# A change to a kernel

A Trainium2 kernel in raw Bass. Each change is traced through the code before it is run; then its result is given, and at the end why.

## The inputs

From the reference program:

~~~python
D_MODEL = 1024
BATCH = 1
SEQ = 512
DEPTH = 2
N_EVEN = (DEPTH + 1) // 2
N_ODD = DEPTH // 2
D_PLE = 256
EPS = 1e-6
CONV_GROUPS = 8
CONV_GROUP_DIM = 64
CONV_DIM = CONV_GROUPS * CONV_GROUP_DIM
CONV_WIDTH = 3
GMLP_HEADS = 8
GMLP_HEAD_DIM = 64
GMLP_DIM = GMLP_HEADS * GMLP_HEAD_DIM
GMLP_CHUNK = 128
EVEN_IN = 3 * CONV_DIM + 2 * GMLP_DIM
EVEN_MIX = CONV_DIM + GMLP_DIM
MLA_HEADS = 8
MLA_NOPE = 64
MLA_ROPE = 32
MLA_V = 64
MLA_QK = MLA_NOPE + MLA_ROPE
Q_LORA = 384
KV_LORA = 256
ROPE_THETA = 10000.0
ATTN_BLOCK = 128
MLSTM_HEADS = 4
MLSTM_QK = 64
MLSTM_V = 128
MLSTM_CHUNK = 64
ODD_IN = Q_LORA + KV_LORA + MLA_ROPE + 2 * MLSTM_HEADS * MLSTM_QK + 2 * MLSTM_HEADS * MLSTM_V + 2 * MLSTM_HEADS
ODD_MIX = MLA_HEADS * MLA_V + MLSTM_HEADS * MLSTM_V
D_FF = -(-8 * D_MODEL // (3 * 256)) * 256
DEPTH_2 = 1
GLA_HEADS = 4
GLA_DK_HEAD = 64
GLA_DV_HEAD = 128
GLA_DK = GLA_HEADS * GLA_DK_HEAD
GLA_DV = GLA_HEADS * GLA_DV_HEAD
GLA_GATE_RANK = 16
GLA_GATE_TAU = 16.0
def setup_inputs(seed=0):
    out = dict(first_inputs(seed))
    for name, value in second_inputs(seed + 1).items():
        if name != "x":
            out[name + "_2"] = value
    return out
def setup_inputs(seed=0):
    import zlib
    import numpy as np
    out = dict(_drawn_inputs(seed))
    spreads = {}
    factors = {'g_ple': 3.712,
     'ev_g_v': 3.423,
     'od_g_qa': 8.0,
     'od_g_kva': 7.628,
     'od_g_q': 8.0,
     'od_g_k': 8.0,
     'od_g_mh': 17.177,
     'gla_b_gate_2': 4.566,
     'gla_norm_2': 29.222,
     'swa_sinks_2': 64.0,
     'ffn_conv_b_2': 24.192,
     'norm_mix_pre_2': 3.241,
     'norm_mix_post_2': 6.798,
     'norm_ffn_pre_2': 4.791,
     'norm_ffn_post_2': 7.002,
     'gla_w_gate_up_2': 2.787,
     'pool_scale_2': 8.0,
     'w_branch_swa_2': 3.461}
    for name, (base, spread) in spreads.items():
        noise = np.random.default_rng([zlib.crc32(name.encode()), seed]).standard_normal(out[name].shape)
        drawn = base * np.exp(spread * noise) if base else spread * noise
        out[name] = __import__('jax').numpy.asarray(drawn.astype(out[name].dtype))
    for name, factor in factors.items():
        out[name] = (out[name] * factor).astype(out[name].dtype)
    return out
~~~

## The kernel

This version passes the check below. Parts that the changes do not touch are left out, as marked.

~~~python
from contextlib import ExitStack
import concourse.bass as bass
from concourse import mybir
F32 = mybir.dt.float32
F32R = mybir.dt.float32r
I32 = mybir.dt.int32
BF16 = mybir.dt.bfloat16
U32 = mybir.dt.uint32
ALU = mybir.AluOpType
ACT = mybir.ActivationFunctionType
AX_X = mybir.AxisListType.X
P = 128
# ... lines 13 to 15 left out
DC = D // P
# ... lines 17 to 23 left out
HT = NT // 2
SLOT = 9 * P
DOWN = (8, 7, 7)
# ... lines 27 to 31 left out
STAGES = [
# ... lines 33 to 39 left out
    ("norm_mix1", 0, 0, 2),
# ... lines 41 to 43 left out
    ("mla", 4, 28, 70),
# ... lines 45 to 83 left out
    base = {}
    for name, units, outs, works in STAGES:
        base[name] = (u, g, m)
# ... lines 87 to 100 left out
class Steps:
    def __init__(self, eng, sem):
        self.eng, self.sem, self.n = eng, sem, 0
    def did(self, ins):
        ins.then_inc(self.sem, 1)
        self.n = self.n + 1
    def settle(self):
        self.eng.wait_ge(self.sem, self.n)
RSQRTS = {"norm_mix0": 1, "norm_ffn0": 3, "norm_ple0": 4, "norm_mix1": 5, "qk": 7, "hv": 8, "norm_ffn1": 9, "norm_ple1": 10,
# ... lines 110 to 114 left out
LEVELS = 8
# ... lines 116 to 126 left out
def ffn_units(up, down):
    order = [(part, 2 * j + b) for j in range(DC // 2) for part in range(len(DOWN)) for b in range(2)]
    return ([("out", up, i) for i in range(2 * FC)]
            + [("out" if part == len(DOWN) - 1 else "half", f"{down}_{part}", c) for part, c in order])
# ... lines 131 to 137 left out
UNITS = {
# ... lines 139 to 145 left out
    "mla": fm("w_mo", 4),
# ... lines 147 to 165 left out
GAINS = {"norm_mix0": "g_mix0", "norm_ffn0": "g_ffn0", "norm_ple0": "g_ple0", "norm_mix1": "g_mix1", "norm_ffn1": "g_ffn1",
         "norm_ple1": "g_ple1", "norm_mix2": "mix_pre", "norm_post": "mix_post", "norm_ffn2": "ffn_pre", "norm_last": "ffn_post"}
BEFORE = {"norm_ffn0": "even_out", "norm_ple0": "ffn0", "norm_mix1": "ple0", "norm_ffn1": "odd_out",
          "norm_ple1": "ffn1", "norm_mix2": "ple1", "norm_post": "block_out", "norm_last": "convffn"}
def gla_order():
    return ([("level", n, i) for n in range(LEVELS) for i in range(NT)]
            + [(part, 2 * c + r) for c in range(2) for part in ("far_a", "far_b") for r in range(2)]
            + [("o", i) for i in range(NT)] + [("sv", 0)])
def swa_order():
    order = []
    for n in range(SWA_STEPS + 2):
        if n < SWA_STEPS:
            order += [("scores", n, e) for e in range(2)]
        if 1 <= n <= SWA_STEPS:
            order += [("turned", n - 1, e) for e in range(2)]
        if n == 2:
            order += [("gla_y", head) for head in range(GLA_HEADS)]
        if n >= 2:
            order.append(("out", n - 2))
    return order
# ... lines 186 to 204 left out
def mla_outs():
    order = [("mo", 0)] + [("scores", part) for part in range(3)]
    for n in range(MLA_HEADS):
        if n + 1 < MLA_HEADS:
            order += [("scores", 3 * n + 3 + part) for part in range(3)]
        order += [("mo", c) for c, half in MO_HALVES.get(n, []) if half == 0]
    return order
def mla_order():
    order = [("q", 0), ("k", 0), ("q", 1), ("k", 1)]
    for n in range(MLA_HEADS):
        order += beside_head(n)
        if n in PAIR_AT:
            order += [("row", PAIR_AT[n]), ("pair", PAIR_AT[n])]
        if n + 2 < MLA_HEADS:
            order += [("q", n + 2), ("k", n + 2)]
        order += [("turned", 3 * n + part) for part in range(3)]
    return order + [("hy", h) for h in range(MLSTM_HEADS)] + [("row", 3), ("pair", 3)]
def build(nc, a, out):
    base, n_units = stage_bases()
    with ExitStack() as ctx:
# ... lines 225 to 282 left out
        SUMS = {"norm_mix0": region(A, T)[0], "norm_ffn0": region(Y_END, T)[0], "norm_ple0": tmp[:, 2, :], "norm_mix1": sums_ple,
# ... lines 284 to 339 left out
        gk, at = region(at, 2, T)
# ... lines 341 to 370 left out
        level_mask = sb("level_mask", [P, LEVELS - 1, P])
# ... lines 372 to 396 left out
        AG = {k: base["mla"][1] + i for i, k in enumerate(mla_outs())}
        AW = {k: base["mla"][2] + i for i, k in enumerate(mla_order())}
        N_TABLES = 6
        THIRD_TABLES = N_TABLES + 1
        N_MASKS = 1 + 3 * (LEVELS - 1)
# ... lines 402 to 414 left out
        tables_loaded = sem("tables_loaded")
# ... lines 416 to 421 left out
        hn_ready = sem("hn_ready")
# ... lines 423 to 456 left out
        masks_ready = sem("masks_ready")
# ... lines 458 to 481 left out
        w_high = sem("w_high")
# ... lines 483 to 534 left out
        def h_ready(eng, norm, c):
# ... lines 536 to 539 left out
            elif norm in ("norm_mix1", "norm_mix2"):
# ... lines 541 to 545 left out
        for name, units, _, _ in STAGES:
            g = base[name][1]
            for kind, array, i in UNITS.get(name, []):
# ... lines 549 to 560 left out
                if name == "mla":
# ... lines 562 to 633 left out
                for c in (0, 1, 5, 2, 3, 6, 4, 7):
                    sp.wait_ge(*((h_updated, DC + LAST_ON_POOL * i + c + 1) if c < LAST_ON_POOL else
                                 (h_ended, (DC - LAST_ON_POOL) * i + c - LAST_ON_POOL + 1)))
                    sp.dma_start(out[:, c, half], h[:, c, half]).then_inc(out_stored, 16)
            sp.wait_ge(turned_ready, 1)
            sp.wait_ge(out_stored, 16 * 2 * DC)
        @block.gpsimd
        def _(pool):
            def split(u, n, r=0):
                s = u % SLOTS
                pool.wait_ge(slot_loaded[s], 16 * r + loaded[u])
                hi = ring_high[:, s, 0:n]
                nc.gpsimd.tensor_tensor(hi, ring[:, s, 0:n], zero[:].to_broadcast([P, n]), ALU.add).then_inc(w_high, 1)
                pool.wait_ge(w_high, SLOTS * r + u + 1)
                nc.gpsimd.tensor_tensor(ring_low[:, s, 0:n], ring[:, s, 0:n], hi.bitcast(F32), ALU.subtract).then_inc(
                    split_ready[s], 1)
            def add_squares(stage):
                n = sums_of(stage)
                for c in range(1, DC):
                    pool.wait_ge(sq_ready, DC * norm_no[stage] + c + 1)
                    if c > 1:
                        pool.wait_ge(sums_made, n + c - 1)
                    nc.gpsimd.tensor_tensor(SUMS[stage], last_square(c), SUMS[stage], ALU.add).then_inc(sums_made, 1)
            def split_stage(name, skip=0):
                u0 = base[name][0]
                units = dict((s[0], s[1]) for s in STAGES)[name]
                u = u0 + skip
                while u < u0 + units:
                    if u - u0 == SLOTS and name == "convffn":
                        add_squares("norm_ffn2")
                    if u - u0 == SLOTS and units == FFN_UNITS:
                        with pool.Fori(1, 2 * FC // SLOTS) as r:
                            for j in range(SLOTS):
                                split(u0 + j, D, r=r)
                        u = u0 + 2 * FC
# ... lines 669 to 674 stand in the diff
            steps.did(nc.gpsimd.memset(ones[:], 1.0))
            steps.settle()
            steps.did(nc.gpsimd.affine_select(out=ident[:], in_=ident[:], compare_op=ALU.not_equal, fill=1.0, base=0,
                                              pattern=[[-1, P]], channel_multiplier=1))
            for half in range(2):
                pool.wait_ge(slot_loaded[0] if half else first_loaded, 16)
                cut = slice(512 * half, 512 * half + 512)
                hi = ring_high[:, 0, cut]
                nc.gpsimd.tensor_tensor(hi, ring[:, 0, cut], zero[:].to_broadcast([P, 512]), ALU.add).then_inc(*((w_high, 1) if half else (first_high, 1)))
                pool.wait_ge(*((w_high, 1) if half else (first_high, 1)))
                nc.gpsimd.tensor_tensor(ring_low[:, 0, cut], ring[:, 0, cut], hi.bitcast(F32), ALU.subtract).then_inc(
                    *((split_ready[0], 1) if half else (first_half, 1)))
            for u in range(1, SLOTS):
                split(u, D)
            pool.wait_ge(tables_loaded, 16 * N_TABLES)
            steps.did(nc.gpsimd.affine_select(out=ws, in_=ws, compare_op=ALU.is_ge, fill=0.0, base=0,
                                              pattern=[[0, 8], [1, P]], channel_multiplier=-1))
            split_stage("even_in", skip=SLOTS)
            for t in (ident_b, neg_after, neg_until, neg_before):
                steps.did(nc.gpsimd.memset(t[:], 0.0))
            steps.settle()
            for t, op, fill, at, step, mult in (
                (ident_b, ALU.not_equal, 1.0, 0, -1, 1), (neg_after, ALU.is_ge, NEG, 0, -1, 1), (neg_until, ALU.is_ge, NEG, -1, 1, -1),
                (neg_before, ALU.is_ge, NEG, 0, 1, -1),
            ):
                steps.did(nc.gpsimd.affine_select(out=t[:], in_=t[:], compare_op=op, fill=fill, base=at,
                                                  pattern=[[step, P]], channel_multiplier=mult))
            for j in range(16):
                last = nc.gpsimd.memset(inv_freq[:, j:j + 1], float(10000.0 ** (-j / 16)))
            last.then_inc(freq_ready, 1)
            for j in range(16):
                last = nc.gpsimd.memset(inv_count[:, j:j + 1], 1.0 / (j + 1))
# ... lines 707 to 725 stand in the diff
                        split(base[name][0] + u, D)
                    pool.wait_ge(rstd_ready, RSQRTS["hv"])
                    for t in range(NT):
                        v = hv[:, t, :].rearrange("p (a b) -> p a b", a=4)
                        nc.gpsimd.tensor_tensor(v, v, rstd[:, 4 * t:4 * t + 4].unsqueeze(2).to_broadcast([P, 4, P]), ALU.mult).then_inc(hv_ready, 1)
# ... lines 731 to 736 stand in the diff
                    v = tmp[:, c % 2, half]
                    nc.gpsimd.tensor_tensor(v, o_last[:, c, half], rstd_row[:, half], ALU.mult).then_inc(last_made, 1)
                    pool.wait_ge(last_made, (DC - LAST_ON_POOL) * i + c - LAST_ON_POOL + 1)
                    nc.gpsimd.tensor_tensor(h[:, c, half], v, h[:, c, half], ALU.add).then_inc(h_ended, 1)
        @block.tensor
        def _(pe):
            def norm_sum(stage):
                m = base[stage][2]
                apart = stage == "norm_post"
                pe.wait_ge(sums_made, sums_of(stage) + DC - 1 - apart)
                for t in range(NT):
                    mm = nc.tensor.matmul(work.bank(m)[:, t:t + 1], SUMS[stage][:, t * P:(t + 1) * P], ones[:, 0:1], start=(t == 0 or not apart),
                                          stop=not apart, skip_group_check=apart)
                if apart:
                    pe.wait_ge(sq_ready, DC * (norm_no[stage] + 1))
                    for t in range(NT):
                        mm = nc.tensor.matmul(work.bank(m)[:, t:t + 1], post_square[:, t * P:(t + 1) * P], ones[:, 0:1], start=False,
                                              stop=True, skip_group_check=True)
                mm.then_inc(work.full[m % BANKS], 1)
            def factor_row(stage):
                m = base[stage][2]
                pe.wait_ge(rstd_ready, RSQRTS[stage])
                if stage in hn_no:
                    wait_hn_chunk(pe, hn_no[stage], DC - 1)
                else:
                    work.wait_free(pe, m + 1)
                for t in range(NT):
                    mm = nc.tensor.transpose(work.bank(m + 1)[:, t * P:(t + 1) * P], rs_col[:, t:t + 1].to_broadcast([P, P]), ident[:])
                mm.then_inc(work.full[(m + 1) % BANKS], 1)
            def keep_busy(n, bank):
                for _ in range(n):
                    nc.tensor.matmul(bank[:].rearrange("p (c t) -> p c t", c=NT), ident_b[:], neg_before[:].unsqueeze(1).to_broadcast([P, NT, P]),
                                     start=True, stop=True)
            def product(o, w, x, start, stop):
                nc.tensor.matmul(o, w(0), x(0), start=start, stop=False)
                nc.tensor.matmul(o, w(0), x(1), start=False, stop=False)
                return nc.tensor.matmul(o, w(1), x(0), start=False, stop=stop)
            def weight(u, at, n=P):
                return lambda p: (ring_high, ring_low)[p][:, u % SLOTS, at:at + n]
            def hn_in(k, p):
                return hn[:, p, k, :]
            def in_order(k):
                pass
            def feature_out(u, g, x, order=range(DC), wait_x=in_order, more=0):
                wait_unit(pe, u, more)
                for i, k in enumerate(order):
                    wait_x(k)
                    mm = product(stream.bank(g)[:], weight(u, k * P), lambda p: x(k, p), i == 0, i == len(order) - 1)
                mm.then_inc(stream.full[g % BANKS], 1)
            def features(u, g, n, x=hn_in, order=range(DC)):
# ... lines 787 to 793 stand in the diff
                    if j == 0 and wait_high:
                        for i in range(n):
                            wait_unit(pe, u + i)
                            wait_high(k)
                            for p in range(2):
                                nc.tensor.matmul(stream.bank(g + i)[:], weight(u + i, k * P)(p), x(k, 0), start=(p == 0), stop=False)
                        wait_x(k)
# ... lines 801 to 807 stand in the diff
                        mm = product(stream.bank(g + i)[:], weight(u + i, k * P), lambda p: x(k, p), j == 0, j == DC - 1)
                        if j == DC - 1:
                            mm.then_inc(stream.full[(g + i) % BANKS], 1)
                    if j in after:
                        after[j]()
            def token_part(u, g, i, wait_x=in_order, between=None):
                for k in range(2):
                    if u + i == 0 and k == 0:
                        pe.wait_ge(first_half, 1)
                    else:
                        wait_unit(pe, u + i)
                    wait_x(2 * i + k)
                    for t in range(NT):
                        if i == 0 and k == 0:
                            stream.wait_free(pe, g + t)
                        mm = product(stream.bank(g + t)[:], lambda p: hn[:, p, 2 * i + k, t * P:(t + 1) * P],
                                     weight(u + i, k * 512, 512), i == 0 and k == 0, i == 3 and k == 1)
                        if i == 3 and k == 1:
                            mm.then_inc(stream.full[(g + t) % BANKS], 1)
                    if k == 0 and between:
                        between()
                if i < 3:
                    mm.then_inc(k_units, 1)
            def token_outs(u, g, wait_x=in_order, after={}, between={}):
                for i in range(4):
                    token_part(u, g, i, wait_x, between.get(i))
                    if i in after:
                        after[i]()
            def y_in(k, p):
                return y[:, p, k, :]
            def hn_wait(stage):
                return lambda k: wait_hn_chunk(pe, hn_no[stage], k)
            def high_wait(stage):
                return lambda k: pe.wait_ge(hn_high, DC * hn_no[stage] + k + 1)
            def even_in():
                u, g, m = base["even_in"]
                token_outs(u, g, hn_wait("norm_mix0"), {2: lambda: norm_sum("norm_mix0"), 3: lambda: factor_row("norm_mix0")})
                token_outs(u + 4, g + 4)
                features(u + 8, g + 8, 1)
                pe.wait_ge(consts_ready, 4)
                pe.wait_ge(v_ready, NT)
                pe.wait_ge(tables_loaded, 16 * N_TABLES)
# ... lines 850 to 859 left out
                features(u + 9, g + 9, 2)
# ... lines 861 to 867 left out
                features(u + 11, g + 11, 9)
            def even_out():
                u, g, _ = base["even_out"]
                order = [4, 5, 6, 7, 0, 1, 2, 3]
# ... lines 872 to 876 left out
                together(u, g, 2, y_in, wait_y, order)
                features(u + 2, g + 2, 6, y_in, order)
            def ffn(stage, norm_stage, ahead):
                u, g, _ = base[stage]
                together(u, g, ahead, hn_in, hn_wait(norm_stage), wait_high=high_wait(norm_stage))
# ... lines 882 to 886 left out
                else:
                    norm_sum(norm_stage)
                    features(u + 2, g + 2, 1)
                    factor_row(norm_stage)
                    features(u + 3, g + 3, 1)
                with pe.Fori(1, 2 * FC // 4) as i:
                    for j in range(4):
                        pe.wait_ge(stream.done[(g + j) % BANKS], i + (g + j) // BANKS)
                        feature_out(u + j, g + j, hn_in, more=i)
# ... lines 896 to 915 left out
            def last_pair(u, n):
                def part_of(b, part, i, between={}):
                    k0, half = sum(DOWN[:part]), HALVES[i]
                    for k in range(DOWN[part]):
                        mm = product(stream.bank(n + b - 2 * i)[:, half], weight(u + 2 * part + b, k * P), lambda p: act[:, p, k0 + k, half],
                                     k0 + k == 0, k0 + k == FC - 1)
                        if k in between:
                            between[k]()
# ... lines 924 to 944 left out
                    mm = nc.tensor.matmul(work.bank(m)[:, at + t:at + t + 1], SUMS["norm_last"][:, at + t * P:at + (t + 1) * P], ones[:, 0:1],
                                          start=True, stop=(i == 0))
                    if i:
                        if t == 0:
                            pe.wait_ge(sq_ready, DC * norm_no["norm_last"] + 10)
                        mm = nc.tensor.matmul(work.bank(m)[:, at + t:at + t + 1], tmp[:, 2, at + t * P:at + (t + 1) * P], ones[:, 0:1],
                                              start=False, stop=True)
                mm.then_inc(last_sum, 1)
            def last_factor_row(i):
                m = base["norm_last"][2] + 2 * i + 1
                pe.wait_ge(rstd_ready, RSQRTS["norm_last"] + i)
                for t in range(HT * i, HT * i + HT):
                    mm = nc.tensor.transpose(work.bank(m)[:, t * P:(t + 1) * P], rs_col[:, t:t + 1].to_broadcast([P, P]), ident[:])
                mm.then_inc(last_factors, 1)
            def ple(stage, norm_stage, layer):
                u, g, _ = base[stage]
                pe.wait_ge(p_split, layer + 1)
                for c in range(DC):
                    stream.wait_free(pe, g + c)
                    if c % 4 == 0:
                        wait_unit(pe, u + c // 4)
                    for k in range(2):
                        mm = product(stream.bank(g + c)[:], weight(u + c // 4, 256 * (c % 4) + k * P), lambda p: p_in[:, p, k, :],
                                     k == 0, k == 1)
                    mm.then_inc(stream.full[(g + c) % BANKS], 1)
                norm_sum(norm_stage)
                stream.wait_free(pe, g + DC)
                feature_out(u + 2, g + DC, hn_in, wait_x=hn_wait(norm_stage))
                factor_row(norm_stage)
                features(u + 3, g + DC + 1, DC - 2)
                n = g + 2 * DC - 1
                stream.wait_free(pe, n)
                wait_unit(pe, u + DC + 1)
                for k in range(DC):
                    mm = product(stream.bank(n)[:], weight(u + DC + 1, k * P), lambda p: hn_in(k, p), k == 0, k == DC - 1)
# ... lines 980 to 986 stand in the diff
                features(u + 4, g + 4, 1)
                stream.wait_free(pe, g + 5)
                wait_unit(pe, u + 5)
                for k in range(DC):
                    mm = product(stream.bank(g + 5)[0:40, :], weight(u + 5, 40 * k, 40), lambda p: hn_in(k, p), k == 0, k == DC - 1)
                mm.then_inc(stream.full[(g + 5) % BANKS], 1)
                features(u + 6, g + 6, 1)
                work.wait_free(pe, m)
                pe.wait_ge(lat_added, 3)
                pe.wait_ge(lat_squared, 5)
                for o in range(2 * NT):
                    mm = nc.tensor.matmul(work.bank(m)[:, o:o + 1], lat_sums[:, o // NT, o % NT * P:(o % NT + 1) * P], ones[:, 0:1],
                                          start=True, stop=True)
                mm.then_inc(work.full[m % BANKS], 1)
                features(u + 7, g + 7, 2)
                work.wait_free(pe, m + 1)
                stream.wait_done(pe, g + 5)
                for t in range(NT):
                    mm = nc.tensor.transpose(work.bank(m + 1)[:, 32 * t:32 * t + 32], small[0:32, t * P:(t + 1) * P], ident[0:32, 0:32])
                mm.then_inc(work.full[(m + 1) % BANKS], 1)
                for j, (at, b) in enumerate(((36, 4), (32, 0))):
                    o = work.bank(m + 2 + j)[0:4, :]
                    work.wait_free(pe, m + 2 + j)
                    nc.tensor.matmul(o, ident[0:40, at:at + 4], small[0:40, :], start=True, stop=False)
                    nc.tensor.matmul(o, row("b_gate", b, 4)[0:1, :], ones[0:1, 0:1].to_broadcast([1, T]), start=False,
                                     stop=True).then_inc(work.full[(m + 2 + j) % BANKS], 1)
                features(u + 9, g + 9, 1)
            def gain_cols():
                m = base["mla_up"][2]
                work.wait_free(pe, m)
                for j, (name, at, n) in enumerate((("g_q", 0, 64), ("g_k", 0, 64), *(("g_mh", P * h, P) for h in range(MLSTM_HEADS)))):
                    mm = nc.tensor.matmul(work.bank(m)[0:n, j:j + 1], row(name, at, n)[0:1, :], ident[0:1, 0:1], start=True, stop=True)
                mm.then_inc(work.full[m % BANKS], 1)
            def token_rows():
                m = TW["rows", 0]
# ... lines 1022 to 1045 left out
            def odd_tokens():
# ... lines 1047 to 1050 left out
                token_outs(u, g, between={0: token_rows, 1: lambda: token_weights(1), 2: lambda: token_weights(3), 3: lambda: token_inter(1)},
                           after={0: lambda: token_weights(0), 1: lambda: token_weights(2), 2: lambda: token_inter(0),
# ... lines 1053 to 1157 left out
            def mo_half(c, half):
                half_out(base["mla"][0] + c, AG["mo", c], (half,))
# ... lines 1160 to 1175 left out
            def mla():
# ... lines 1177 to 1179 left out
                head_scores(0)
                mo_half(0, 1)
                for n in range(MLA_HEADS):
                    if n + 1 < MLA_HEADS:
                        head_scores(n + 1)
                    if n == 0:
                        chunk_scores(0)
                        chunk_scores(1)
                    if n == 1:
                        for c in range(NT - 1):
                            for a in range(2):
                                chunk_state(c, a)
                    if n in (2, 3):
                        for c in range(2 * n - 4, 2 * n - 2):
                            chunk_hidden(c)
                    for c, half in MO_HALVES.get(n, []):
                        mo_half(c, half)
                    if n in PAIR_AT:
                        pair_out(PAIR_AT[n])
                    if n + 2 < MLA_HEADS:
                        head_turn(n + 2)
                    head_turned(n)
                pe.wait_ge(hv_ready, NT)
                for h in range(MLSTM_HEADS):
                    turn_chunk("hy", h, hv)
            def odd_out():
                u, g, _ = base["odd_out"]
                def wait_y(k):
                    if k < 3:
                        pe.wait_ge(y_low_made, k + 1)
                    else:
                        work.wait_done(pe, AW["hy", k - 4] if k >= 4 else AW["pair", k])
                order = [0, 1, 2, 4, 5, 6, 7, 3]
                together(u, g, 2, y_in, wait_y, order, {2: lambda: pair_out(3)})
                features(u + 2, g + 2, 6, y_in, order)
# ... lines 1215 to 1227 stand in the diff
                for n in range(4):
                    stream.wait_done(pe, g + 5 + n)
                for n in range(LEVELS):
                    if n:
                        pe.wait_ge(pair_ready, n)
                    for half in range(2):
                        for r in range(2):
                            work.wait_free(pe, GW["level", n, 2 * half + r])
                        for o in range(4):
                            for r in range(2):
                                m = GW["level", n, 2 * half + r]
                                i, c = 2 * half + o // 2, o % 2
                                cut = (slice(64 * r, 64 * r + 64), c, slice(i * P, (i + 1) * P))
                                lhs, rhs = (pair[cut[0], n % 2, c, cut[2]],) * 2 if n else (gk[cut], gq[cut])
                                mm = nc.tensor.matmul(work.bank(m)[:, o * P:(o + 1) * P], lhs, rhs, start=True, stop=True)
                                if o == 3:
                                    mm.then_inc(work.full[m % BANKS], 1)
                    if n < 4:
                        token_part(u + 9, g + 9, n)
                    else:
                        features(us + n - 4, gs + n - 4, 1)
                features(us + 4, gs + 4, 1)
                pe.wait_ge(far_ready, 1)
                for c in range(2):
                    cuts = [(slice(64 * r, 64 * r + 64), c) for r in range(2)]
                    k = lambda r, n: kd[cuts[r][0], c, n * P:(n + 1) * P]
                    q = lambda r, n, w: qd[cuts[r][0], c, n * P:(n + w) * P]
                    for r in range(2):
                        work.wait_free(pe, GW["far_a", 2 * c + r])
                    for o, w, kn, qn in ((0, 1, 0, 0), (1, 2, 3, 2), (3, 1, 2, 1)):
                        for r in range(2):
                            m = GW["far_a", 2 * c + r]
                            mm = nc.tensor.matmul(work.bank(m)[:, o * P:(o + w) * P], k(r, kn), q(r, qn, w), start=True, stop=True)
                            if o == 3:
                                mm.then_inc(work.full[m % BANKS], 1)
# ... lines 1263 to 1267 left out
                features(us + 5, gs + 5, 1)
# ... lines 1269 to 1284 left out
                features(base["pool"][0], base["pool"][1], 1)
# ... lines 1286 to 1293 left out
            def half_out(u, g, halves):
                for i in halves:
# ... lines 1296 to 1298 left out
                    for k in range(4 * i, 4 * i + 4):
                        mm = product(stream.bank(g)[:], weight(u, k * P), lambda p: hn_in(k, p), k == 0, k == DC - 1)
# ... lines 1301 to 1316 left out
            def step_out(n):
                two = n // 4
# ... lines 1319 to 1328 left out
                keys = [(2 * two, P, 2 * P, 0), (2 * two + 1, 3 * P, P, P)] + ([(2 * two - 1, 0, P, 0)] if two else [])
# ... lines 1330 to 1334 left out
            def swa():
# ... lines 1336 to 1339 left out
                for n in range(len(SWA_BESIDE) // 2):
                    if n < SWA_STEPS:
                        two, c = divmod(n, 4)
                        for e in range(2):
                            work.wait_free(pe, SW["scores", n, e])
                        for s in range(2):
                            i, at = 2 * two + s, 256 * s
# ... lines 1347 to 1408 left out
            def block_out():
# ... lines 1410 to 1413 left out
                features(u + 1, g + 1, 7, merged_in)
# ... lines 1415 to 1422 left out
            mla()
# ... lines 1424 to 1446 left out
        def _(scalar):
            steps = Steps(scalar, act_steps)
# ... lines 1449 to 1626 left out
            def odd_in():
                g, m = base["odd_in"][1:]
                for c in range(5):
                    if c == 3:
                        take_row("norm_mix1")
# ... lines 1632 to 1737 left out
            def mla():
# ... lines 1739 to 1802 left out
            def gla():
                for n in range(3, LEVELS):
# ... lines 1805 to 1807 left out
                scalar.wait_ge(exponent_ready, LEVELS)
# ... lines 1809 to 1911 left out
            for to, src in ((g_v, a["rows"][0:512].partition_broadcast(P)), (ws, a["w_s"]), (b_rows, a["b_s"][0]),
                            (w_gate_up[:], a["w_gate_up"]), (pos_i[:], a["positions"]),
                            (rows[:], a["rows"][ROWS["g_q"]:ROWS["gla_norm"]].partition_broadcast(P))):
                scalar.dma_start(to, src).then_inc(tables_loaded, 16)
# ... lines 1916 to 1920 left out
            ple("ple0", "norm_mix1")
# ... lines 1922 to 1924 left out
            mla()
            pre_norm("norm_ffn1")
            scalar.dma_start(rows[:, 0:ROWS_N - ROWS["gla_norm"]], a["rows"][ROWS["gla_norm"]:ROWS_N].partition_broadcast(P)).then_inc(
                tables_loaded, 16)
# ... lines 1929 to 1942 left out
        def _(dve):
            steps = Steps(dve, dve_steps)
            calls = [0]
            def rsqrt(n, to=rstd, bank=None, row_bank=None):
                calls[0] += 1
                dve.wait_ge(rs_guessed, calls[0])
                if row_bank is None:
                    guess, one, two = rs0[:, 0:n], rt[:, 0, 0:n], rt[:, 1, 0:n]
                else:
                    guess, one, two = (work.bank(row_bank)[:, j * n:j * n + n] for j in range(3))
# ... lines 1953 to 1959 left out
                steps.did(nc.vector.scalar_tensor_tensor(two, one, -0.5, ms[:, 0:n], ALU.mult, ALU.mult))
                steps.settle()
                nc.vector.scalar_tensor_tensor(to[:, 0:n], two, 1.5, rs0[:, 0:n], ALU.add, ALU.mult).then_inc(rstd_ready, 1)
# ... lines 1963 to 2017 left out
            def last_factor(i):
                calls[0] += 1
                bank, at, cut = work.bank(base["norm_last"][2] + 2 * i + 1), T // 2 * i, slice(HT * i, HT * i + HT)
                guess, one, two = (bank[:, at + HT * j:at + HT * j + HT] for j in range(3))
# ... lines 2022 to 2024 left out
                steps.did(nc.vector.scalar_tensor_tensor(two, one, -0.5, ms[:, cut], ALU.mult, ALU.mult))
                steps.settle()
                nc.vector.scalar_tensor_tensor(rs_col[:, cut], two, 1.5, rs0[:, cut], ALU.add, ALU.mult).then_inc(rstd_ready, 1)
# ... lines 2028 to 2035 left out
            def even_in():
                u, g, m = base["even_in"]
                dve.wait_ge(tables_loaded, 16 * N_TABLES)
# ... lines 2039 to 2141 left out
            def rope_angles():
                dve.wait_ge(tables_loaded, 16 * N_TABLES)
# ... lines 2144 to 2169 left out
            def odd_in():
# ... lines 2171 to 2181 left out
                work.wait_done(dve, base["norm_mix1"][2] + 1)
# ... lines 2183 to 2423 left out
            def mla():
# ... lines 2425 to 2430 left out
                        pair_shares(PAIR_AT[n])
                    if n + 1 < MLA_HEADS:
                        head_scores(n + 1)
                    if n == 0:
                        for h in range(MLSTM_HEADS):
                            take_scores(h)
                        inter_queries()
                    if n == 1:
                        for c in range(NT - 1):
                            for a in range(2):
                                take_state(c, a)
                    if n == 6:
                        rsqrt(16)
                    if n in (2, 3):
                        for c in range(2 * n - 4, 2 * n - 2):
                            take_hidden(c)
                    for c in mo_ended(n):
                        take_mo(c)
                    if n in PAIR_AT:
                        take_pair(PAIR_AT[n])
                    if n + 2 < MLA_HEADS:
                        head_turn(n + 2)
                    if n == 4:
                        for t in range(NT):
                            hv_sums(t)
                    if n == 7:
                        pair_shares(3)
                    take_turned(n)
                for j in range(2):
                    pair_low(j)
                gate_hidden(0)
                pair_low(2)
                for h in range(MLSTM_HEADS):
                    if h + 1 < MLSTM_HEADS:
                        gate_hidden(h + 1)
# ... lines 2466 to 2478 stand in the diff
                cut = lambda x, half: x.rearrange("p c (n two s) -> p (c n) two s", two=2, s=s)[:, :, half, :]
                e = pair[:, n % 2]
                dve.wait_ge(decay_ready, n)
                steps.did(nc.vector.tensor_tensor(cut(e, 0), cut(e, 0), cut(gk, 0), ALU.mult))
                nc.vector.tensor_tensor(cut(e, 1), cut(e, 1), cut(gq, 1), ALU.mult).then_inc(pair_ready, 1)
            def take_rows(to, n, scale=1.0):
                stream.wait_full(dve, n)
                nc.vector.scalar_tensor_tensor(to, stream.bank(n)[0:to.shape[0], :], scale, rstd_row[0:to.shape[0], :], ALU.mult,
                                               ALU.mult).then_inc(stream.done[n % BANKS], 1)
            def take_level(n):
                for q in range(NT):
                    m = GW["level", n, q]
                    work.wait_full(dve, m)
                    acc = near[:, 2 * (q // 2):2 * (q // 2) + 2, :].rearrange("p t (c r b) -> p (t c) r b", c=2, r=2)[:, :, q % 2, :]
                    o = work.bank(m)[:].rearrange("p (a b) -> p a b", a=4)
                    if n == 0:
                        x = nc.vector.tensor_tensor(acc, o, ident[:].unsqueeze(1).to_broadcast([P, 4, P]), ALU.mult)
                    else:
                        work.wait_done(dve, GW["level", n - 1, q])
                        x = nc.vector.copy_predicated(
                            acc, level_mask[:, n - 1, :].bitcast(U32).unsqueeze(1).to_broadcast([P, 4, P]), o)
                    x.then_inc(work.done[m % BANKS], 1)
            def gla():
                g, s = base["gla_in"][1] + 5, base["swa"][1]
                work.wait_done(dve, base["norm_mix2"][2] + 1)
                take_rows(g_low, g - 1)
                for c in range(2):
                    take_rows(gq[:, c, :], g + c, 64 ** -0.5)
                dve.wait_ge(freq_ready, 2)
                nc.vector.memset(pu[:, :, 0:16], 0.0).then_inc(pad_ready, 1)
                dve.wait_ge(logit_logged, 1)
                dve.wait_ge(masks_ready, N_MASKS)
                steps.did(nc.vector.scalar_tensor_tensor(logit, logit, 0.0, log_p, ALU.min, ALU.subtract))
                steps.settle()
                take_rows(gk[:, 0, :], g + 2)
                for c in range(2):
# ... lines 2515 to 2526 stand in the diff
                pairs_of(2)
                for c in range(2):
                    steps.did(nc.vector.tensor_scalar(tot16[:, c, :], cum[:, c, :].rearrange("p (a b) -> p a b", b=P)[:, :, P - 1],
                                                      1.0 / 16, None, ALU.mult))
                for n in range(3, LEVELS):
                    take_level(n - 2)
                    exponents(n)
                    pairs_of(n)
                steps.settle()
                nc.vector.tensor_copy(stat[:, 0:1], tot16[:, 0, 0:1]).then_inc(exponent_ready, 1)
                take_level(LEVELS - 2)
                for c in range(2):
                    take_rows(sqT[:, c, :], s + c, 64 ** -0.5)
                dve.wait_ge(far_exp, 1)
                for c in range(2):
                    steps.did(nc.vector.tensor_tensor(kd[:, c, 0:3 * P], kd[:, c, 0:3 * P], gk[:, c, 0:3 * P], ALU.mult))
                    for slot, i in enumerate((1, 3, 2)):
                        v = qd[:, c, slot * P:(slot + 1) * P]
                        steps.did(nc.vector.tensor_tensor(v, v, gq[:, c, i * P:(i + 1) * P], ALU.mult))
                    steps.settle()
                    steps.did(nc.vector.tensor_scalar(kd[:, c, 3 * P:4 * P], kd[:, c, 0:P], exp_tot[:, c, 1:2], None, ALU.mult))
                    x = nc.vector.tensor_scalar(qd[:, c, 3 * P:4 * P], qd[:, c, P:2 * P], exp_tot[:, c, 2:3], None, ALU.mult)
                    if c == 0:
                        steps.did(x)
                    else:
                        x.then_inc(far_ready, 1)
                take_level(LEVELS - 1)
                for c in range(2, 4):
                    take_rows(sqT[:, c, :], s + c, 64 ** -0.5)
                for i in range(NT):
                    work.wait_done(dve, GW["level", LEVELS - 1, i])
                for i in range(NT):
                    nc.vector.tensor_copy(stat[:, 60 + i:61 + i], near[:, i, 0:1]).then_inc(near_ready, 1)
                take_rows(skT[:, 0, :], s + 4)
# ... lines 2561 to 2563 left out
                take_rows(svT, s + 5)
# ... lines 2565 to 2580 left out
            def take_pool(c):
                if c == 0:
                    dve.wait_ge(pad_ready, 1)
                take_rows(pu[:, c, 16:16 + T], base["pool"][1] + c)
# ... lines 2585 to 2610 left out
            def take_step(n):
                two, c = divmod(n, 4)
                m, cols_of = SW["out", n], slice(256 * two, 256 * two + 256)
# ... lines 2614 to 2660 left out
            def merge_gate(b, c):
# ... lines 2662 to 2664 left out
                take_rows(tmp[:, c % 2, :], merge_at(b, "gate", c)[1])
# ... lines 2666 to 2723 left out
            ple("ple0", "norm_mix1")
# ... lines 2725 to 2727 left out
            mla()
# ... lines 2729 to 2847 left out
~~~

## The check

Each version is built for the chip and then run in the instruction-level simulator with its race detector on. The run must end, and the outputs must be finite and agree with the reference within bounds. A version can fail by a data race, a semaphore race, a deadlock, NaN or inf, wrong values, a read of memory that it has not written, or a refusal by the build. The simulator fills memory that was never written with NaN and refuses most reads of bytes that still belong to an earlier tile. The race detector takes semaphore waits and drains, with what follows from them, as order. Queue order serves between TensorE's matmuls and transposes, except in the row-tile case below; on another engine it does not order a compute instruction's write after an earlier compute instruction's read, whatever the distance. It also counts as data races, when nothing orders them, two engines on one PSUM bank and 32-partition quadrant, reads included; two matmuls from different row tiles of one tiling mode into one bank and quadrant; and two Pool instructions in which different Q7 cores both read or both write the same 16 partitions, the cores being counted from each operand's start partition. A wait on an engine's compute instruction covers its earlier compute instructions. Most reads of SBUF or PSUM bytes last written under another tensor's name are refused, padding included.

## Change 1, to the kernel above

~~~diff
--- before.py
+++ after.py
@@ -669,6 +669,20 @@
                         continue
                     split(u, unit_size(u))
                     u += 1
+            def level_masks():
+                masks = Steps(pool, masks_ready)
+                masks.did(nc.gpsimd.memset(level_mask[:], 0.0))
+                for n in range(1, LEVELS):
+                    s = 1 << (n - 1)
+                    v = level_mask[:, n - 1, :].rearrange("p (n two s) -> p n two s", two=2, s=s)[:, :, 1, :]
+                    masks.settle()
+                    masks.did(nc.gpsimd.memset(v, 1.0))
+                    masks.settle()
+                    masks.did(nc.gpsimd.affine_select(out=v, in_=v, compare_op=ALU.is_ge, fill=0.0, base=0,
+                                                      pattern=[[-2 * s, P // (2 * s)], [0, s]], channel_multiplier=1))
+                    masks.settle()
+                    masks.did(nc.gpsimd.affine_select(out=v, in_=v, compare_op=ALU.is_ge, fill=0.0, base=s - 1,
+                                                      pattern=[[2 * s, P // (2 * s)], [0, s]], channel_multiplier=-1))
             steps = Steps(pool, consts_ready)
             nc.gpsimd.memset(zero[:], 0.0)
             steps.did(nc.gpsimd.memset(ident[:], 0.0))
@@ -707,19 +721,6 @@
             last.then_inc(freq_ready, 1)
             split_stage("even_out")
             split_stage("ffn0")
-            masks = Steps(pool, masks_ready)
-            masks.did(nc.gpsimd.memset(level_mask[:], 0.0))
-            for n in range(1, LEVELS):
-                s = 1 << (n - 1)
-                v = level_mask[:, n - 1, :].rearrange("p (n two s) -> p n two s", two=2, s=s)[:, :, 1, :]
-                masks.settle()
-                masks.did(nc.gpsimd.memset(v, 1.0))
-                masks.settle()
-                masks.did(nc.gpsimd.affine_select(out=v, in_=v, compare_op=ALU.is_ge, fill=0.0, base=0,
-                                                  pattern=[[-2 * s, P // (2 * s)], [0, s]], channel_multiplier=1))
-                masks.settle()
-                masks.did(nc.gpsimd.affine_select(out=v, in_=v, compare_op=ALU.is_ge, fill=0.0, base=s - 1,
-                                                  pattern=[[2 * s, P // (2 * s)], [0, s]], channel_multiplier=-1))
             for name, units, _, _ in STAGES:
                 if name == "odd_out":
                     for u in range(3):
@@ -731,6 +732,8 @@
                     split_stage(name, skip=3)
                 elif units and name not in ("even_in", "even_out", "ffn0"):
                     split_stage(name)
+                if name == "mla":
+                    level_masks()
             for i, half in enumerate(HALVES):
                 pool.wait_ge(last_row, i + 1)
                 for c in range(LAST_ON_POOL, DC):
@@ -787,7 +790,7 @@
                 for i in range(n):
                     stream.wait_free(pe, g + i)
                     feature_out(u + i, g + i, x, order)
-            def together(u, g, n, x, wait_x, order=range(DC), after={}, wait_high=None):
+            def together(u, g, n, x, wait_x, order=range(DC), after={}, wait_high=None, late=0):
                 for i in range(n):
                     stream.wait_free(pe, g + i)
                 for j, k in enumerate(order):
@@ -801,7 +804,7 @@
                         for i in range(n):
                             nc.tensor.matmul(stream.bank(g + i)[:], weight(u + i, k * P)(0), x(k, 1), start=False, stop=False)
                         continue
-                    for i in range(n):
+                    for i, j, k in [(i, j, k) for i in range(n - (j < late))] + [(n - 1, b, order[b]) for b in range(j) if j == late]:
                         if j == 0:
                             wait_unit(pe, u + i)
                         wait_x(k)
@@ -980,7 +983,7 @@
                     mm.then_inc(*((hn_left, 1) if k < DC - 1 else (stream.full[n % BANKS], 1)))
             def odd_in():
                 u, g, m = base["odd_in"]
-                together(u, g, 3, hn_in, hn_wait("norm_mix1"))
+                together(u, g, 3, hn_in, hn_wait("norm_mix1"), late=2)
                 norm_sum("norm_mix1")
                 features(u + 3, g + 3, 1)
                 factor_row("norm_mix1")
@@ -1215,13 +1218,13 @@
             def gla_in():
                 u, g, m = base["gla_in"]
                 token_outs(u, g, hn_wait("norm_mix2"), {1: lambda: norm_sum("norm_mix2"), 3: lambda: factor_row("norm_mix2")})
-                features(u + 4, g + 4, 3)
+                features(u + 4, g + 4, 2)
                 stream.wait_done(pe, g + 4)
                 for c in range(2):
                     work.wait_free(pe, m + c)
                     nc.tensor.matmul(work.bank(m + c)[:], w_gate_up[:, c * P:(c + 1) * P], g_low, start=True,
                                      stop=True).then_inc(work.full[(m + c) % BANKS], 1)
-                features(u + 7, g + 7, 2)
+                features(u + 6, g + 6, 3)
             def gla():
                 u, g, _ = base["gla_in"]
                 us, gs, _ = base["swa"]
@@ -2466,13 +2469,15 @@
                     hy_low(h)
                 take_pair(3)
                 pair_low(3)
-            def exponents(n):
+            def exponents(n, between=None):
                 s = 1 << (n - 1)
                 c4 = cum.rearrange("p c (n two s) -> p (c n) two s", two=2, s=s)
                 e4 = pair[:, n % 2].rearrange("p c (n two s) -> p (c n) two s", two=2, s=s)
                 left, right = c4[:, :, 0, :], c4[:, :, 1, :]
                 mid = c4[:, :, 0, s - 1:s].to_broadcast([P, T // s, s])
                 steps.did(nc.vector.tensor_tensor(e4[:, :, 0, :], mid, left, ALU.subtract))
+                if between:
+                    between()
                 nc.vector.tensor_tensor(e4[:, :, 1, :], right, mid, ALU.subtract).then_inc(exponent_ready, 1)
             def pairs_of(n):
                 s = 1 << (n - 1)
@@ -2515,12 +2520,11 @@
                     for i in range(NT):
                         tile = slice(i * P, (i + 1) * P)
                         steps.did(nc.vector.tensor_tensor_scan(cum[:, c, tile], ones[:], logit[:, c, tile], 0.0, ALU.mult, ALU.add))
-                take_rows(gk[:, 1, :], g + 3)
-                steps.settle()
+                steps.settle()
+                dve.wait_ge(tables_loaded, 16 * THIRD_TABLES)
+                exponents(1, lambda: take_rows(gk[:, 1, :], g + 3))
                 for c in range(4):
                     stream.wait_done(dve, g + c)
-                dve.wait_ge(tables_loaded, 16 * THIRD_TABLES)
-                exponents(1)
                 pairs_of(1)
                 exponents(2)
                 take_level(0)
~~~

### Trace

1. The hunks, in order.
- Pool: the mask code becomes `level_masks()`; touches `level_mask`, `masks_ready`.
- Pool: the old block after `split_stage("ffn0")` goes.
- Pool: `if name == "mla": level_masks()` inside the stage loop.
- PE `together`: new parameter `late=0`.
- PE `together`: the loop `for i in range(n)` becomes a list of triples `(i, j, k)`; touches stream banks g..g+n-1 and the ring slots of u..u+n-1.
- PE `odd_in`: passes `late=2` with n = 3.
- PE `gla_in`: 3+2 feature outputs become 2+3 around the `w_gate_up` matmuls.
- DVE `exponents`: optional `between` call between its two halves.
- DVE `gla`: `take_rows(gk[:, 1, :], g + 3)` moves into `exponents(1)`, and the four `wait_done` lines move after it.

2. The masks: is the count still what the consumer waits for? `N_MASKS = 1 + 3 * (LEVELS - 1)` = 1 + 21 = 22. The function does one memset and, for n = 1..7, one memset and two `affine_select`, so 22 again, each separated by `masks.settle()`. The first trip has s = 1 and v of 64 elements, the last s = 64 and v of one run of 64. The name `masks` is local and `Steps` starts at 0 with the single call. `masks_ready` has no other increment on the printed lines.

3. Can the later place block? The loop meets "mla" through the `elif` and then calls `level_masks()` before "odd_out". The function waits only on its own Pool increments, and the splits ahead of it serve stages that DVE ends before it waits for the masks in `gla`, so no cycle appears. DVE still runs `dve.wait_ge(masks_ready, N_MASKS)` before `copy_predicated`. The removed block carried no other wait. `level_mask` comes from its own `sb("level_mask", ...)`, so moving its writes later meets no other tensor in the printed lines.

4. `together` with `late=0`, for the other callers: `n - (j < 0)` is n, and the second list runs `for b in range(j) if j == late`, which is `range(0)` at j = 0 and filtered out for larger j. The triples are (0, j, k)..(n-1, j, k), as before. The loop now rebinds j and k to the same values, so `if j in after` is unchanged. Those callers close.

5. `together` in `odd_in`: n = 3, `late=2`, order 0..7.
- j = 0: `range(3 - 1)` gives (0,0,0), (1,0,0). `wait_unit` is executed for u and u+1 only.
- j = 1: (0,1,1), (1,1,1).
- j = 2: the first list uses `range(3 - 0)`, giving (0,2,2), (1,2,2), (2,2,2); the second appends (2,0,0), (2,1,1).
- j = 3..7: three triples each; the last carries `stream.full` for each bank.
All eight k are present once for each unit, but the order for unit 2 is k = 2, 0, 1, 3, ..., 7.

6. Question: what does the triple (2,2,2) wait for? The body is `if j == 0: wait_unit(pe, u + i)`, then `wait_x(k)`, then the product. Here j = 2, so no `wait_unit` for u+2 runs before its first product reads `weight(u + 2, 2 * P)`, that is, `ring_high` and `ring_low` in slot (u+2) % SLOTS. The wait for u+2 comes only with the next triple, (2,0,0).

7. Does anything else order that read? Pool writes these bytes in `split`, with `.then_inc(split_ready[s], 1)` on the low half. PE's waits for u and u+1 are met by Pool instructions that precede the split of u+2, and a wait covers only earlier ones. `wait_x(2)` is `hn_wait("norm_mix1")`, on a chunk of `hn`; its producer is not a split of u+2 on the printed lines. The stream-bank waits at the top of `together` concern the evacuation of PSUM banks. Earlier PE waits on Pool belong to earlier units. Later waits, such as those for u+3, come after the read. The Trainium skill's overview says the engines run in parallel and synchronize only through semaphores. Thus the PE read of slot (u+2) and the Pool writes of it are unordered, even where Pool happens to run ahead in time.

8. Is the arithmetic right as well? For (2,2,2), `start` is `j == 0` = False, so the first product into bank g+2 goes in without the clear. Then (2,0,0) calls `product(..., True, False)`. The Trainium skill's PSUM page states that a first matmul clears the bank's written bits and overwrites what it writes. The k = 2 contribution to bank g+2 is therefore lost, and unit 2 sums only seven of eight chunks. That is one block of 128 features among the outputs of `odd_in`, a second and independent fault, finite but wrong. Whether a group check objects to an opening `start=False` cannot be told from the printed lines.

9. `gla_in` in PE: units u+4, u+5 first, then u+6, u+7, u+8; bank numbers g+4..g+8 in the same order. `stream.wait_done(pe, g + 4)` needs DVE's `take_rows(g_low, g - 1)`, with DVE's g at the stage's +5, so stage +4. It is produced before the wait. The matmuls on `m + c` do not depend on unit 6. No cycle appears.

10. `exponents(1, ...)` in DVE: `steps.settle()` follows the scans of `cum`, and `tables_loaded` is still waited for before `pair` is written. The call between takes stage +8 into `gk[:, 1, :]`; neither half of `exponents` reads `gk`. The full wait needs `features(u + 6, g + 6, 3)`, which waits for no exponent. The `wait_done` lines on g+0..g+3 still stand before `pairs_of(1)`, so its reads of `gk` and `gq`, if it makes them, are covered. Its hidden lines are not judged.

11. Weighing. Two faults sit in one line: an unguarded read of the ring at (2,2,2), certain on every schedule for a detector that works by order, and a `start=True` that discards k = 2. The race occurs at the read itself, before any output is compared, so it is met first. Forecast: the run stops with a data race between PE's weight read for unit u+2 of `odd_in` and Pool's split of that slot; wrong values stand behind it.

Verdict before the run: it fails with a data race (chance of passing: 3 in 100).

### Result

The version failed with a data race.

~~~text
RaceCondition: Single-core race (core 0)
READ(s_ring_high) without proper synchronization with prior op WRITE(s_ring_high) which is Pool instruction #269, but this READ is only synchronized with Pool instructions through #268.
Prior Instruction I-1125 :  PL TensorTensor wait:S[slot_loaded0]>=496 out=[dt.float32r@s_ring_high_set:[[4608, 128], [1, 1024]]] in=[dt.float32@s_ring_set:[[4608, 128], [1, 1024]], dt.float32@s_zero_set:[[1, 128], [0, 1024]]] op=AluOpType.add  update:S[w_high]++1
Current Instruction I-3935 :  PE Matmult wait:S[hn_ready]>=27 out=[dt.float32@stream_bank2_set:[[512, 128], [1, 512]]] in=[dt.float32r@s_hn_51_set+1024:[[8192, 128], [1, 512]], dt.float32r@s_ring_high_set+256:[[4608, 128], [1, 128]]] start_tensor_calc=False stop_tensor_calc=False tile_size=(128, 128) tile_position=(0, 0) 
~~~

## Trying a fix

Steps 6 and 7 found it: PE I-3935 reads `s_ring_high` +256 against hn +1024, k = 2, unordered after Pool #269, I-1125. Its `start_tensor_calc=False` on bank 2 confirms step 8. The catch-up must begin with b = 0 and precede `late`, so `wait_unit` and `start` come first.

~~~diff
--- before.py
+++ after.py
@@ -805,5 +805,5 @@
                             nc.tensor.matmul(stream.bank(g + i)[:], weight(u + i, k * P)(0), x(k, 1), start=False, stop=False)
                         continue
-                    for i, j, k in [(i, j, k) for i in range(n - (j < late))] + [(n - 1, b, order[b]) for b in range(j) if j == late]:
+                    for i, j, k in [(i, j, k) for i in range(n - (j <= late))] + [(n - 1, b, order[b]) for b in range(j + 1) if j == late]:
                         if j == 0:
                             wait_unit(pe, u + i)
~~~

At j = 2 the triples become (0,2,2), (1,2,2), (2,0,0), (2,1,1), (2,2,2), so unit 2 waits and starts first and keeps all eight chunks. With `late=0` the old order returns, and j and k keep their values for `after`. The waits for earlier hn chunks come after later ones, which a count wait allows. The remaining risk is a hidden fault in the moved masks, `gla_in` or `exponents`; their traced waits close. Chance of passing: 89 in 100.

The patched version passed the check.

The run confirms that the new order closes the race, and its outputs agree with the reference; the patched version was not run on a chip. It is a cure: `wait_unit` and `start=True` come first for unit 2, no wait is added, and the delay of unit 2 stays. "The catch-up must begin with b = 0" is too strong: keying the wait and `start` to the unit's first triple would also serve. No hunk was tested alone.

## Why change 1 failed

The overview page of the Trainium skill gives the rule: engines synchronize only through semaphores. In the passing kernel every i ran `wait_unit` at j = 0, before its first product.

On a chip (not run) the unordered read is real, yet its product would be overwritten by the later `start=True` of (2, 0, 0), by the PSUM page. The same order loses k = 2, so the output would be wrong anyway.

The trace in hindsight. Step 6 decided it, and step 7 ruled out another ordering. Step 7 relied on the bodies of `wait_unit` and `wait_hn_chunk`, which are left out; the message bears it out. Step 10 is wrong that `pairs_of` has hidden lines: its whole body is printed, and it does read `gk` and `gq`, after the four `wait_done` lines. Step 8's open doubt, whether a group check objects to an opening `start=False`, is settled for the build alone: the failing version was built, and the run stopped at that matmul's read of the weights. Its second fault, the lost k = 2 product, follows from the code and the PSUM page but was not run to an output; the patched version does not have it, since unit 2 now begins at b = 0. The changes of steps 3, 9 and 10 stand in the patched version, which passed.

To carry over. When a loop that issues matmuls is reordered, write out the new sequence for each output and check that a wait for the operand still precedes its first read and that `start=True` still goes with the first product.
